# A change to a kernel

A Trainium2 kernel in Tile. Each change is traced through the code before it is run; then its result is given, and at the end why.

## The inputs

From the reference program:

~~~python
D_MODEL = 2048
BATCH = 1
SEQ = 256
DEPTH = 1
CHUNK = 64
EPS = 1e-6
A_HEAD_DIM = 64
A_WIDTH = D_MODEL // 2
A_HEADS = A_WIDTH // A_HEAD_DIM
A_LEFT_CHUNKS = 8
A_BAND = (A_LEFT_CHUNKS + 1) * CHUNK
MAX_REL = 128
N_REL = 2 * MAX_REL + 1
B_WIDTH = D_MODEL - A_WIDTH
B_GROUPS = 8
B_GROUP_DIM = B_WIDTH // B_GROUPS
B_BLOCK = 128
IN_WIDTH = 3 * A_WIDTH + 2 * B_WIDTH
D_FF = 5504
N_MOD = 9
kernel_name = "hybrid_chunk_attn_gmlp_macaron_block"
_first_inputs = setup_inputs
_narrow_inputs = setup_inputs
~~~

The reference program's inputs, by name, type and shape:

~~~text
x: float32 [1, 256, 2048]
c: float32 [1, 2048]
w_ada: float32 [1, 2048, 18432]
b_ada: float32 [1, 18432]
ffn1_pre_g: float32 [1, 2048]
ffn1_post_g: float32 [1, 2048]
ffn1_w_gu: float32 [1, 2048, 11008]
ffn1_w_down: float32 [1, 5504, 2048]
mix_pre_g: float32 [1, 2048]
mix_post_g: float32 [1, 2048]
w_in: float32 [1, 2048, 5120]
rel_bias: float32 [1, 16, 257]
ln_v_g: float32 [1, 1024]
ln_v_b: float32 [1, 1024]
w_s: float32 [1, 8, 128, 128]
b_s: float32 [1, 8, 128]
g_out_a: float32 [1, 1024]
g_out_b: float32 [1, 1024]
w_out: float32 [1, 2048, 2048]
ffn2_pre_g: float32 [1, 2048]
ffn2_post_g: float32 [1, 2048]
ffn2_w_gu: float32 [1, 2048, 11008]
ffn2_w_down: float32 [1, 5504, 2048]
~~~

## The kernel

This version passes the check below.

~~~python
import itertools
import math
from contextlib import ExitStack
import numpy as np
import concourse.bass as bass
import concourse.tile as tile
from concourse import mybir
from concourse.masks import make_identity
from concourse._compat import with_exitstack
F32 = mybir.dt.float32
F32R = mybir.dt.float32r
AF = mybir.ActivationFunctionType
ALU = mybir.AluOpType
AX = mybir.AxisListType
P = 128
D = 2048
KT = D // P
S = 256
NT = S // P
FF = 5504
AW = 1024
HD = 64
GROUPS = 8
EPS = 1e-6
CH = 512
CHUNKS = [(c, min(CH, FF - c)) for c in range(0, FF, CH)]
MAX_REL = 128
MASKED = -1e30
HUGE = 3.0e38
V_PRE = (0, 16, 32)
V_POST = (48, 64, 80)
V_GA, V_GB, V_BS = 96, 104, 112
V_N = 120
SH, SC, GT = (0, 3, 6), (1, 4, 7), (2, 5, 8)
class Lazy:
    def __init__(self, tc, stack, name, bufs, before=None):
        self.args, self.before, self.pool = (tc, stack, name, bufs), before, None
    def tile(self, *args, **kw):
        if self.pool is None:
            if self.before:
                self.before()
            tc, stack, name, bufs = self.args
            self.pool = stack.enter_context(tc.tile_pool(name=name, bufs=bufs))
        return self.pool.tile(*args, **kw)
@with_exitstack
def block_kernel(ctx: ExitStack, tc: tile.TileContext, a: dict, out: bass.AP):
    nc = tc.nc
    PSUM = bass.MemoryType.PSUM
    const = ctx.enter_context(tc.tile_pool(name="const", bufs=1))
    yp = ctx.enter_context(tc.tile_pool(name="yp", bufs=1))
    hp = ctx.enter_context(tc.tile_pool(name="hp", bufs=1))
    wraw = ctx.enter_context(tc.tile_pool(name="wraw", bufs=3))
    wsp = ctx.enter_context(tc.tile_pool(name="wsp", bufs=4))
    adap = ctx.enter_context(tc.tile_pool(name="adap", bufs=2))
    sm = ctx.enter_context(tc.tile_pool(name="sm", bufs=4))
    pmm = ctx.enter_context(tc.tile_pool(name="pmm", bufs=6, space=PSUM))
    ptr = ctx.enter_context(tc.tile_pool(name="ptr", bufs=2, space=PSUM))
    uid = [0]
    def nm(s):
        uid[0] += 1
        return f"{s}_{uid[0]}"
    dr = ctx.enter_context(tc.tile_pool(name="dr", bufs=1, space=bass.MemoryType.DRAM))
    x_dram = dr.tile([S, D], F32, tag="x1", name="x1")
    xp = ctx.enter_context(tc.tile_pool(name="xp", bufs=1))
    def load_x(src):
        res = [xp.tile([P, D], F32, tag=f"x{t}", name=nm(f"x{t}")) for t in range(NT)]
        for t in range(NT):
            nc.sync.dma_start(res[t], src[t * P:(t + 1) * P, :])
        return res
    x = load_x(a["x"])
    c_bc = const.tile([P, D], F32, tag="c_bc", name="c_bc")
    nc.sync.dma_start(c_bc, a["c"].partition_broadcast(P))
    vec = const.tile([P, V_N], F32, tag="vec", name="vec")
    nc.sync.dma_start(vec, a["vec"])
    bada = const.tile([P, 9 * KT], F32, tag="bada", name="bada")
    nc.sync.dma_start(bada, a["b_ada"])
    ident = const.tile([P, P], F32, tag="ident", name="ident")
    make_identity(nc, ident)
    mhalf = const.tile([P, 1], F32, tag="mhalf", name="mhalf")
    nc.gpsimd.memset(mhalf, -0.5)
    mod = const.tile([P, 9 * KT], F32, tag="mod", name="mod")
    gmul = const.tile([P, 3 * KT], F32, tag="gmul", name="gmul")
    warm = sm.tile([P, 1], F32, tag="r", name="warm", bufs=8)
    nc.scalar.activation(warm, mhalf, AF.Silu)
    def mm3(ps, st, mv, start, stop):
        (ah, al), (wh, wl) = st, mv
        nc.tensor.matmul(ps, ah, wh, start=start, stop=False)
        nc.tensor.matmul(ps, ah, wl, start=False, stop=False)
        nc.tensor.matmul(ps, al, wh, start=False, stop=stop)
    def load(src, off, n):
        raw = wraw.tile([P, 2048], F32, tag="raw", name=nm("raw"))
        nc.sync.dma_start(raw[:, :n], src[off:off + P * n].rearrange("(p n) -> p n", p=P))
        return raw
    order = {"ada": (None, 0), "split": []}
    def after(inst, first):
        tc.add_manual_dep(inst.ins, first.ins.name, mybir.DependencyInfo(
            mybir.DependencyClass.NoSync, mybir.DependencyReason.DATA), reason="order")
    slots = {"seq": itertools.repeat(wsp), "hold": None}
    def use_slots(*parts, once=()):
        flat = lambda ps: [p for p, n in ps for _ in range(n)]
        slots["seq"] = itertools.chain(flat(once), itertools.cycle(flat(parts)))
    def slot():
        pool = next(slots["seq"])
        if pool is adap:
            st = adap.tile([P, D], F32R, tag="ada", name=nm("adas"))
            return st[:, :1024], st[:, 1024:]
        return (pool.tile([P, 1024], F32R, tag="hi", name=nm("hi")),
                pool.tile([P, 1024], F32R, tag="lo", name=nm("lo")))
    def split(raw):
        n = raw.shape[1]
        hi, lo = slot()
        i_hi = nc.scalar.copy(hi[:, :n], raw)
        i_lo = nc.vector.tensor_tensor(lo[:, :n], raw, hi[:, :n].bitcast(F32), op=ALU.subtract)
        order["last"] = (i_hi, i_lo)
        if order["split"]:
            on_act, on_dve = order["split"].pop(0)
            after(i_hi, on_act)
            after(i_lo, on_dve)
        return hi, lo
    def new_sums(tag, n):
        sums = sm.tile([P, n + 1], F32, tag=tag, name=nm(tag), bufs=2)
        nc.gpsimd.memset(sums[:, n:n + 1], EPS)
        return sums
    def square(junk, v, sums, i, width):
        return nc.scalar.activation(junk, v, AF.Square, scale=width ** -0.5, accum_out=sums[:, i:i + 1])
    def rstd(sums):
        ms = sm.tile([P, 1], F32, tag="ms", name=nm("ms"))
        nc.vector.tensor_reduce(ms, sums, axis=AX.X, op=ALU.add)
        r = sm.tile([P, 1], F32, tag="r", name=nm("r"), bufs=8)
        nc.gpsimd.tensor_tensor(r, ms, mhalf, op=ALU.pow)
        return r
    ada_queue = [(m, k) for m in (GT[0], SC[1], SH[1], SC[2], SH[2], GT[1], GT[2]) for k in range(KT)]
    def ada_block(m, kt, spare=None):
        if spare:
            st = yp.tile([P, D], F32, tag=spare, name=nm("ada"))
        else:
            st = adap.tile([P, D], F32, tag="ada", name=nm("ada"))
        i = m * KT + kt
        nc.sync.dma_start(st, a["w_ada"][i * P:(i + 1) * P, :])
        inst = nc.vector.tensor_tensor_reduce(
            out=st, in0=st, in1=c_bc, scale=1.0, scalar=bada[:, i:i + 1],
            op0=ALU.mult, op1=ALU.add, accum_out=mod[:, i:i + 1],
        )
        last, n = order["ada"]
        if n:
            after(inst, last)
            order["ada"] = (last, n - 1)
    def gain(i, k0, k1):
        nc.vector.scalar_tensor_tensor(
            out=gmul[:, i * KT + k0:i * KT + k1], in0=mod[:, SC[i] * KT + k0:SC[i] * KT + k1],
            scalar=1.0, in1=vec[:, V_PRE[i] + k0:V_PRE[i] + k1], op0=ALU.add, op1=ALU.mult,
        )
    tick_acc = [0.0, 0.0]
    def tick():
        tick_acc[0] += tick_acc[1]
        while tick_acc[0] >= 1.0:
            tick_acc[0] -= 1.0
            if ada_queue:
                ada_block(*ada_queue.pop(0))
    def flush_ada(m):
        while (m, KT - 1) in ada_queue:
            ada_block(*ada_queue.pop(0))
    def gate(i, factor, gp):
        col = sm.tile([P, KT], F32, tag="gcol", name=nm("gcol"), bufs=1)
        nc.vector.scalar_tensor_tensor(
            out=col, in0=mod[:, GT[i] * KT:(GT[i] + 1) * KT], scalar=factor,
            in1=vec[:, V_POST[i]:V_POST[i] + KT], op0=ALU.mult, op1=ALU.mult,
        )
        ps = ptr.tile([KT, P], F32, tag="tr", name=nm("gps"))
        nc.tensor.transpose(ps, col, ident)
        row = sm.tile([KT, P], F32, tag="xn", name=nm("grow"), bufs=2)
        nc.scalar.copy(row, ps)
        gd = dr.tile([KT, P], F32, tag=f"gd{i}", name=nm("gd"))
        nc.sync.dma_start(gd, row)
        g = gp.tile([P, D], F32, tag="gate", name=nm("gate"))
        nc.sync.dma_start(g, gd[:, :].rearrange("k p -> (k p)").partition_broadcast(P))
        return g
    def new_h():
        return (hp.tile([P, KT, S], F32R, tag="hhi", name=nm("hhi")),
                hp.tile([P, KT, S], F32R, tag="hlo", name=nm("hlo")))
    def split_act(h32, hi, lo):
        i_hi = nc.scalar.copy(hi, h32)
        return i_hi, nc.vector.tensor_tensor(lo, h32, hi.bitcast(F32), op=ALU.subtract)
    def pre(i, x, t, ssq, h):
        hi, lo = h
        r = rstd(ssq)
        ts = slice(t * P, (t + 1) * P)
        dg = sm.tile([P, P], F32, tag="xn", name=nm("dg"), bufs=2)
        nc.vector.tensor_scalar(dg, ident, r, None, op0=ALU.mult)
        for j in range(4):
            ps = ptr.tile([P, 4, P], F32, tag="tr", name=nm("xtp"))
            for q in range(4):
                nc.tensor.matmul(ps[:, q, :], x[t][:, (4 * j + q) * P:(4 * j + q + 1) * P], dg, start=True, stop=True)
            h32 = sm.tile([P, 4, P], F32, tag="h32", name=nm("h32"), bufs=2)
            for q in range(4):
                kt = 4 * j + q
                g1 = gmul[:, i * KT + kt:i * KT + kt + 1]
                s1 = mod[:, SH[i] * KT + kt:SH[i] * KT + kt + 1]
                if q:
                    nc.scalar.activation(h32[:, q, :], ps[:, q, :], AF.Identity, bias=s1, scale=g1)
                else:
                    nc.vector.tensor_scalar(h32[:, q, :], ps[:, q, :], g1, s1, op0=ALU.mult, op1=ALU.add)
            inst = split_act(h32, hi[:, 4 * j:4 * j + 4, ts], lo[:, 4 * j:4 * j + 4, ts])
            if t == 0:
                order["split"] += [inst] * 2
        order["ada"] = (inst[1], 2)
    def y_done(t, n, y, ysq, g, junk, behind=None):
        ns = slice(n * CH, (n + 1) * CH)
        inst = square(junk, y[t][:, ns], ysq[t], n, D)
        if behind:
            after(inst, behind[0])
        r = rstd(ysq[t]) if n == 3 else None
        nc.vector.tensor_tensor(y[t][:, ns], y[t][:, ns], g[:, ns], op=ALU.mult)
        return r
    def new_ysq():
        return [new_sums("ysq", 4) for _ in range(NT)]
    def post(x, t, y, r):
        xsq = new_sums("xsq", 4)
        for j in range(4):
            js = slice(j * CH, (j + 1) * CH)
            i_x = nc.vector.scalar_tensor_tensor(out=x[t][:, js], in0=y[t][:, js], scalar=r, in1=x[t][:, js], op0=ALU.mult, op1=ALU.add)
            junk = sm.tile([P, CH], F32, tag="xn", name=nm("junk"), bufs=2)
            i_sq = square(junk, x[t][:, js], xsq, j, D)
        if t == 0:
            order["split"] += [(i_sq, i_x)] * 2
        return xsq
    LEAD = 8
    def ffn(wgu, wdn, h, avp, ahp, plan, rate, gate_of, finish, lead=(), after_lead=(), ahead=None):
        hi, lo = h
        C = len(CHUNKS)
        ps_of, acc, act_of, stat = {}, {}, {}, {}
        def hst(kt, t):
            return hi[:, kt, t * P:(t + 1) * P], lo[:, kt, t * P:(t + 1) * P]
        def banks(n_tr=0):
            res = [pmm.tile([P, CH], F32, tag="mm", name=nm("gu")) for _ in range(4 - n_tr)]
            res += [ptr.tile([P, CH], F32, tag="tr", name=nm("gu")) for _ in range(n_tr)]
            return [[res[2 * b + t] for t in range(NT)] for b in range(2)]
        def gu_load(c, p):
            off, w = CHUNKS[c]
            return load(wgu, 2 * D * off + p * P * 4 * w, 4 * w)
        def visit(c, p, start, stop, bank_outer=False, raw=None):
            w = CHUNKS[c][1]
            raw = raw or gu_load(c, p)
            tick()
            sp = [split(raw[:, 2 * q * w:2 * (q + 1) * w]) for q in range(2)]
            todo = [(q, b, t) for q in range(2) for b in range(2) for t in range(NT)]
            if bank_outer:
                todo.sort(key=lambda v: (v[1], v[2], v[0]))
            for q, b, t in todo:
                mv = (sp[q][0][:, b * w:(b + 1) * w], sp[q][1][:, b * w:(b + 1) * w])
                mm3(ps_of[c][b][t][:, :w], hst(2 * p + q, t), mv, start and q == 0, stop and q == 1)
        def lead_chunk(c, sp):
            w = CHUNKS[c][1]
            ps_of[c] = banks()
            sp = list(sp)
            def mm(kt, t):
                for b in range(2):
                    mv = (sp[kt][0][:, b * w:(b + 1) * w], sp[kt][1][:, b * w:(b + 1) * w])
                    mm3(ps_of[c][b][t][:, :w], hst(kt, t), mv, kt == 0, kt == KT - 1)
            for kt in range(KT + LEAD):
                if kt < KT and kt >= len(sp):
                    raw = gu_load(c, kt // 2)
                    sp += [split(raw[:, 2 * q * w:2 * (q + 1) * w]) for q in range(2)]
                if kt < KT:
                    mm(kt, 0)
                if kt >= LEAD:
                    mm(kt - LEAD, 1)
        def spill(c):
            if c not in acc:
                if c >= 4:
                    tl = yp.tile([P, D], F32, tag=f"y{c - 4}", name=nm("acc"))
                    acc[c] = [[tl[:, (2 * b + t) * CH:(2 * b + t + 1) * CH] for t in range(NT)] for b in range(2)]
                else:
                    pr = (slots["hold"].tile([P, 1024], F32, tag="hi", name=nm("acc")),
                          slots["hold"].tile([P, 1024], F32, tag="lo", name=nm("acc")))
                    acc[c] = [[pr[b][:, t * CH:(t + 1) * CH] for t in range(NT)] for b in range(2)]
                for b in range(2):
                    for t in range(NT):
                        nc.scalar.copy(acc[c][b][t], ps_of[c][b][t])
            else:
                for b in range(2):
                    for t in range(NT):
                        nc.vector.tensor_tensor(acc[c][b][t], acc[c][b][t], ps_of[c][b][t], op=ALU.add)
            del ps_of[c]
        def act(c):
            w = CHUNKS[c][1]
            res = []
            for t in range(NT):
                gu = [ps_of[c][b][t][:, :w] for b in range(2)]
                if c in acc:
                    for b in range(2):
                        nc.vector.tensor_tensor(acc[c][b][t], acc[c][b][t], gu[b], op=ALU.add)
                    gu = [acc[c][b][t] for b in range(2)]
                av = avp.tile([P, CH], F32, tag="av", name=nm("av"), bufs=2)
                nc.scalar.activation(av[:, :w], gu[0], AF.Silu)
                nc.vector.tensor_tensor(av[:, :w], av[:, :w], gu[1], op=ALU.mult)
                res.append(av)
            act_of[c] = res
            del ps_of[c]
        def trans(c):
            nk = CHUNKS[c][1] // P
            stat[c] = []
            for t in range(NT):
                av = act_of[c][t]
                ps = ptr.tile([P, 4, P], F32, tag="tr", name=nm("atp"))
                for q in range(nk):
                    nc.tensor.transpose(ps[:, q, :], av[:, q * P:(q + 1) * P], ident)
                if c == C - 1:
                    ah, al = (sm.tile([P, 4, P], F32R, tag="h32" if t else "xn", name=nm("aw"), bufs=2) for _ in range(2))
                else:
                    ah = ahp.tile([P, 4, P], F32R, tag=f"ah{t}", name=nm("ah"), bufs=2)
                    al = ahp.tile([P, 4, P], F32R, tag=f"al{t}", name=nm("al"), bufs=2)
                nc.scalar.copy(ah[:, :nk, :], ps[:, :nk, :])
                nc.vector.tensor_tensor(al[:, :nk, :], ps[:, :nk, :], ah[:, :nk, :].bitcast(F32), op=ALU.subtract)
                stat[c].append((ah, al))
        y = []
        def down(cs):
            fresh = not y
            if fresh:
                y.extend(yp.tile([P, D], F32, tag=f"y{t}", name=nm(f"y{t}")) for t in range(NT))
            for n in range(4):
                ns = slice(n * CH, (n + 1) * CH)
                ps = [pmm.tile([P, CH], F32, tag="mm", name=nm("dn")) for _ in range(NT)]
                for c in cs:
                    off, w = CHUNKS[c]
                    nk = w // P
                    raw = load(wdn, D * off + n * P * nk * CH, nk * CH)
                    tick()
                    for k0 in range(0, nk, 2):
                        wh, wl = split(raw[:, k0 * CH:(k0 + 2) * CH])
                        for t in range(NT):
                            for k in range(k0, k0 + 2):
                                s = slice((k - k0) * CH, (k - k0 + 1) * CH)
                                st = (stat[c][t][0][:, k, :], stat[c][t][1][:, k, :])
                                mm3(ps[t], st, (wh[:, s], wl[:, s]), c == cs[0] and k == 0, c == cs[-1] and k == nk - 1)
                for t in range(NT):
                    if fresh:
                        nc.scalar.copy(y[t][:, ns], ps[t])
                    else:
                        nc.vector.tensor_tensor(y[t][:, ns], y[t][:, ns], ps[t], op=ALU.add)
        def down_last(c, g):
            off, w = CHUNKS[c]
            nk = w // P
            ysq = new_ysq()
            blocks = []
            tail = ahead is None
            for i in range(nk):
                raw = load(wdn, D * off + i * P * 2048, 2048)
                tick()
                for q in range(2):
                    wh, wl = split(raw[:, q * 1024:(q + 1) * 1024])
                    blocks += [(wh[:, :CH], wl[:, :CH]), (wh[:, CH:], wl[:, CH:])]
            if not tail:
                ahead()
            def mm(t, n):
                ps = pmm.tile([P, CH], F32, tag="mm", name=nm("dn"))
                for k in range(nk):
                    mm3(ps, (stat[c][t][0][:, k, :], stat[c][t][1][:, k, :]), blocks[n * nk + k], k == 0, k == nk - 1)
                return ps
            def evac(t, n, ps):
                ns = slice(n * CH, (n + 1) * CH)
                nc.vector.tensor_tensor(y[t][:, ns], y[t][:, ns], ps, op=ALU.add)
                return y_done(t, n, y, ysq, g, avp.tile([P, CH], F32, tag="av", name=nm("junk"), bufs=2))
            with tc.high_priority():
                for n in range(4):
                    r = evac(0, n, mm(0, n))
                late = [mm(1, n) for n in range(4)]
                if not tail:
                    finish(0, y, r)
                for n in range(4):
                    r1 = evac(1, n, late[n])
                if tail:
                    finish(0, y, r)
                finish(1, y, r1)
        todo, ready = [], []
        if plan:
            kts, credit = 0, 0.0
            held = plan[0][0]
            first(0)
            raw = gu_load(*plan[0])
            kts = 1
            for v, (c, p) in enumerate(plan):
                while kts < 2 * p + 2:
                    first(kts)
                    kts += 1
                fresh = c not in ps_of
                if fresh:
                    for o in [o for o in ps_of if o != held]:
                        spill(o)
                    ps_of[c] = banks(0 if c == held else 2)
                rest = plan[v + 1:]
                nxt = [d for d, _ in rest if d != held]
                stop = c not in [d for d, _ in rest] or (c != held and nxt and nxt[0] != c)
                visit(c, p, fresh, bool(stop), bank_outer=v > 0, raw=raw)
                raw = None
                credit += 0.2
                while credit >= 1.0:
                    credit -= 1.0
                    if kts < KT:
                        first(kts)
                        kts += 1
                if p == KT // 2 - 1:
                    if ready:
                        trans(ready[-1])
                    act(c)
                    ready.append(c)
            for o in list(ps_of):
                spill(o)
            todo = [c for c in sorted(acc, reverse=True) if c not in ready]
            started = todo + ready
            todo += [c for c in range(C) if c not in started]
        else:
            todo = list(range(C))
        tick_acc[1] = rate if plan else 0.0
        for c in todo:
            if plan and c not in acc and slots["hold"] is not None:
                use_slots((wsp, 4), (slots["hold"], 3))
                slots["hold"] = None
            p0 = max(p for d, p in plan if d == c) + 1 if c in acc else 0
            pm, pe = (p0 + KT // 2) // 2, KT // 2
            if lead and c == 0:
                lead_chunk(0, lead)
                use_slots(*after_lead)
                p0 = pe
            else:
                ps_of[c] = banks()
            for p in range(p0, pe):
                if p == pm:
                    for r in ready:
                        if r not in stat:
                            trans(r)
                visit(c, p, p == p0, p == pe - 1)
            act(c)
            tick_acc[1] = rate
            if c == C - 1:
                g = gate_of()
                tick_acc[1] = 0.0
            if len(ready) == 2:
                down(ready)
                ready = []
            ready.append(c)
        trans(C - 1)
        down_last(C - 1, g)
    h = new_h()
    pts = []
    xsq = [new_sums("xsq", 1) for _ in range(NT)]
    for t in range(NT):
        junk = yp.tile([P, D], F32, tag="y0", name=nm("junk"))
        square(junk, x[t], xsq[t], 0, D)
    nc.scalar.activation(c_bc, c_bc, AF.Silu)
    for t in range(NT):
        r = rstd(xsq[t])
        for j in range(4):
            xn = sm.tile([P, CH], F32, tag="xn", name=nm("xn"), bufs=2)
            nc.vector.tensor_scalar(xn, x[t][:, j * CH:(j + 1) * CH], r, None, op0=ALU.mult)
            if len(pts) < 6:
                ps = pmm.tile([P, 4, P], F32, tag="mm", name=nm("xtp"))
            else:
                ps = ptr.tile([P, 4, P], F32, tag="tr", name=nm("xtp"))
            for q in range(4):
                nc.tensor.transpose(ps[:, q, :], xn[:, q * P:(q + 1) * P], ident)
            pts.append(ps)
    xnT = [xp.tile([P, 8, S], F32, tag=f"x{i}", name=nm("xnT")) for i in range(2)]
    for j in range(4):
        for t in range(NT):
            dst = xnT[j // 2][:, 4 * (j % 2):4 * (j % 2) + 4, t * P:(t + 1) * P]
            if t:
                nc.scalar.copy(dst, pts[4 * t + j])
            else:
                nc.vector.tensor_copy(dst, pts[4 * t + j])
    def first(kt):
        ada_block(SC[0], kt, "y0" if kt == 1 else None)
        ada_block(SH[0], kt, "y1" if kt == 1 else None)
        gain(0, kt, kt + 1)
        h32 = sm.tile([P, S], F32, tag="h32", name=nm("h32"), bufs=2)
        nc.scalar.activation(h32, xnT[kt // 8][:, kt % 8, :], AF.Identity,
                             bias=mod[:, SH[0] * KT + kt:SH[0] * KT + kt + 1], scale=gmul[:, kt:kt + 1])
        split_act(h32, h[0][:, kt, :], h[1][:, kt, :])
    win_off = [0]
    def in_visit():
        raw = load(a["w_in"], win_off[0], 2048)
        win_off[0] += P * 2048
        tick()
        return [split(raw[:, 1024 * q:1024 * (q + 1)]) for q in range(2)]
    PLAN = []
    turn = [4, 5, 3, 2, 1]
    for ps_ in ((0,), (1, 2), (3, 4), (5,)):
        first_two = [(c, p) for p in ps_ for c in ((turn[0], 0) if PLAN else (0, turn[0]))]
        PLAN += first_two + [(c, p) for c in turn[1:] for p in ps_]
        turn = turn[::-1]
    PLAN += [(c, p) for p in (6, 7) for c in (4, 0)]
    wx = ExitStack()
    wx1 = slots["hold"] = wx.enter_context(tc.tile_pool(name="wx1", bufs=3))
    h2, x1, sp1 = [], [], []
    if True:
        avp = wx.enter_context(tc.tile_pool(name="av1", bufs=2))
        gp = wx.enter_context(tc.tile_pool(name="gp1", bufs=1))
        ahs = ExitStack()
        ahp = Lazy(tc, ahs, "ah1", 2)
        def ahead1():
            ahs.close()
            pre = wx.enter_context(tc.tile_pool(name="pre1", bufs=2))
            rest = ((adap, 2), (pre, 2), (wsp, 4), (wx1, 3))
            use_slots(*rest, once=((wx1, 1),) + rest)
            for _ in range(3):
                sp1.extend(in_visit())
        def gate1():
            flush_ada(SH[1])
            gain(1, 0, KT)
            x1.extend(load_x(a["x"]))
            return gate(0, 0.5, gp)
        def finish1(t, y, r):
            if not h2:
                h2.extend(new_h())
            pre(1, x1, t, post(x1, t, y, r), h2)
            nc.sync.dma_start(x_dram[t * P:(t + 1) * P, :], x1[t])
        ffn(a["w_gu1"], a["w_dn1"], h, avp, ahp, PLAN, 0.7, gate1, finish1, ahead=ahead1)
    h = h2
    tick_acc[1] = 0.0
    bt = vec[:, V_BS:V_BS + GROUPS]
    def in_pair(between=(), sp=(), lag=0):
        between = list(between)
        ps = [[pmm.tile([P, CH], F32, tag="mm", name=nm("pj")) for _ in range(NT)] for _ in range(2)]
        sp = list(sp)
        def mm(kt, t, b):
            ts = slice(t * P, (t + 1) * P)
            mv = (sp[kt][0][:, b * CH:(b + 1) * CH], sp[kt][1][:, b * CH:(b + 1) * CH])
            mm3(ps[b][t], (h[0][:, kt, ts], h[1][:, kt, ts]), mv, kt == 0, kt == KT - 1)
        for kt in range(KT + lag):
            if kt < KT and kt >= len(sp):
                sp += in_visit()
            for b in range(2):
                if kt < KT:
                    mm(kt, 0, b)
                if kt >= lag:
                    mm(kt - lag, 1, b)
            if between and kt % 2:
                between.pop(0)()
        return ps
    def merge(rows, m, vcol, t, j):
        ts = slice(t * P, (t + 1) * P)
        tp = ptr.tile([P, 4, P], F32, tag="tr", name=nm("mt"))
        for q in range(4):
            nc.tensor.transpose(tp[:, q, :], rows[:, (4 * j + q) * P:(4 * j + q + 1) * P], ident)
        h32 = sm.tile([P, 4, P], F32, tag="h32", name=nm("h32"), bufs=2)
        nc.vector.tensor_tensor(h32, tp, vec[:, vcol + 4 * j:vcol + 4 * j + 4].unsqueeze(2).to_broadcast([P, 4, P]), op=ALU.mult)
        split_act(h32, m[0][:, 4 * j:4 * j + 4, ts], m[1][:, 4 * j:4 * j + 4, ts])
    pa = in_pair(sp=sp1, lag=LEAD)
    tick_acc[1] = 0.9
    use_slots((wsp, 1))
    wx.close()
    oa = yp.tile([P, NT, AW], F32, tag="y0", name="oa")
    vr = yp.tile([P, 2, NT, CH], F32, tag="y1", name="vr")
    uv = [xp.tile([P, 2, AW], F32, tag=f"x{t}", name=nm("uv")) for t in range(NT)]
    with tc.tile_pool(name="at", bufs=1) as at:
        kz = [at.tile([P, 4, 2, S], F32R, tag=f"kz{i}", name=f"kz{i}") for i in range(2)]
        for i in range(2):
            nc.gpsimd.memset(kz[i][64:128, :, 0, :].bitcast(F32), 0.0)
            nc.gpsimd.memset(kz[i][0:64, :, 1, :].bitcast(F32), 0.0)
        def load_bias(h0):
            bias = at.tile([P, 2, S], F32, tag="bias", name=nm("bias"), bufs=2)
            nc.sync.dma_start(bias, a["rel"][:, h0:h0 + 2, :])
            nc.gpsimd.memset(bias[0:64, :, S - 64:S], MASKED)
            return bias
        def qk_rows(ps, which, t, qt):
            row = at.tile([P, CH], F32, tag="row", name=nm("row"), bufs=2)
            ts = slice(t * P, (t + 1) * P)
            if which == 0:
                nc.scalar.mul(row, ps, 1.0 / math.sqrt(HD))
            else:
                nc.scalar.copy(row, ps)
            tp = ptr.tile([P, 4, P], F32, tag="tr", name=nm("qkt"))
            for q in range(4):
                nc.tensor.transpose(tp[:, q, :], row[:, q * P:(q + 1) * P], ident)
            if which == 0:
                nc.scalar.copy(qt[0][:, :, ts], tp)
                nc.vector.tensor_tensor(qt[1][:, :, ts], tp, qt[0][:, :, ts].bitcast(F32), op=ALU.subtract)
            else:
                for j in range(2):
                    ps_ = slice(64 * j, 64 * j + 64)
                    nc.scalar.copy(kz[0][ps_, :, j, ts], tp[ps_])
                    nc.vector.tensor_tensor(kz[1][ps_, :, j, ts], tp[ps_], kz[0][ps_, :, j, ts].bitcast(F32), op=ALU.subtract)
        def qk(ps):
            qt = [at.tile([P, 4, S], F32R, tag=f"qt{i}", name=nm("qt")) for i in range(2)]
            for which in range(2):
                for t in range(NT):
                    qk_rows(ps[which][t], which, t, qt)
            return qt
        biases = {}
        def attend(gi, qt, pr, t):
            if t == 0:
                biases[pr] = load_bias(gi * 8 + 2 * pr)
            bias = biases[pr]
            nk = P * (t + 1)
            nb = t + 1
            ts = slice(t * P, (t + 1) * P)
            sp = pmm.tile([P, 2, S], F32, tag="mm", name=nm("sp"))
            mm3(sp[:, :, :nk], (qt[0][:, pr, ts], qt[1][:, pr, ts]),
                (kz[0][:, pr, :, :nk], kz[1][:, pr, :, :nk]), True, True)
            sb = at.tile([P, 2, S], F32, tag="sb", name=nm("sb"), bufs=3)
            mx = sm.tile([P, 2], F32, tag="mx", name=nm("mx"))
            sumx = sm.tile([P, 2], F32, tag="sumx", name=nm("sumx"))
            for j in range(2):
                nc.vector.tensor_tensor_reduce(
                    out=sb[:, j, :nk], in0=sp[:, j, :nk], in1=bias[:, j, S - nk:S],
                    scale=-1.0, scalar=HUGE, op0=ALU.add, op1=ALU.min, accum_out=mx[:, j:j + 1],
                )
                nc.scalar.activation(sb[:, j, :nk], sb[:, j, :nk], AF.Exp, bias=mx[:, j:j + 1], scale=-1.0,
                                     accum_out=sumx[:, j:j + 1])
            rs = sm.tile([P, 2], F32, tag="rs", name=nm("rs"))
            nc.vector.reciprocal(rs, sumx)
            pt = ptr.tile([P, 4, P], F32, tag="tr", name=nm("pt"))
            for j in range(2):
                for b in range(nb):
                    nc.tensor.transpose(pt[:, j * nb + b, :], sb[:, j, b * P:(b + 1) * P], ident)
            pts = at.tile([P, 4, P], F32, tag="pts", name=nm("pts"), bufs=2)
            nc.scalar.copy(pts[:, :2 * nb, :], pt[:, :2 * nb, :])
            po = ptr.tile([P, 2, HD], F32, tag="tr", name=nm("po"))
            for j in range(2):
                hc = (2 * pr + j) * HD
                for b in range(nb):
                    nc.tensor.matmul(po[:, j, :], pts[:, j * nb + b, :], vr[:, gi, b, hc:hc + HD],
                                     start=b == 0, stop=b == nb - 1)
            for j in range(2):
                hc = gi * CH + (2 * pr + j) * HD
                nc.vector.tensor_scalar(oa[:, t, hc:hc + HD], po[:, j, :], rs[:, j:j + 1], None, op0=ALU.mult)
        def units(gi, qt):
            return [lambda pr=pr, t=t: attend(gi, qt, pr, t) for pr in range(4) for t in range(NT)]
        qt = qk(pa)
        pb = in_pair()
        for i in range(2):
            for t in range(NT):
                nc.scalar.copy(vr[:, i, t, :], pb[i][t])
        pa = in_pair(units(0, qt))
        qt = qk(pa)
        pb = in_pair(units(1, qt))
    mxs = ExitStack()
    mbp = mxs.enter_context(tc.tile_pool(name="mb", bufs=1))
    m_b = [mbp.tile([P, 8, S], F32R, tag=f"m{i}", name=f"mb{i}") for i in range(2)]
    with tc.tile_pool(name="bp", bufs=1) as bp:
        lng = bp.tile([P, AW], F32, tag="lng", name="lng")
        nc.sync.dma_start(lng, a["ln_v_g"].partition_broadcast(P))
        lnb = bp.tile([P, AW], F32, tag="lnb", name="lnb")
        nc.sync.dma_start(lnb, a["ln_v_b"].partition_broadcast(P))
        wst = bp.tile([P, GROUPS, P], F32, tag="wst", name="wst")
        nc.sync.dma_start(wst, a["w_s"])
        nc.gpsimd.memset(wst[64:128, :, 0:64], 0.0)
        m_a = [bp.tile([P, 8, S], F32R, tag=f"m{i}", name=f"ma{i}") for i in range(2)]
        def norm_v(t):
            v = uv[t][:, 1, :]
            st = sm.tile([P, 2, 6], F32, tag="bst", name=nm("bst"), bufs=2)
            for b in range(2):
                nc.vector.bn_stats(st[:, b, :], v[:, b * CH:(b + 1) * CH])
            mv = sm.tile([P, 2], F32, tag="bmv", name=nm("bmv"), bufs=2)
            nc.vector.bn_aggr(mv, st)
            ve = sm.tile([P, 1], F32, tag="ms", name=nm("ve"))
            nc.vector.tensor_scalar(ve, mv[:, 1:2], EPS, None, op0=ALU.add)
            r = sm.tile([P, 1], F32, tag="r", name=nm("r"), bufs=8)
            nc.gpsimd.tensor_tensor(r, ve, mhalf, op=ALU.pow)
            nc.vector.tensor_scalar(v, v, mv[:, 0:1], r, op0=ALU.subtract, op1=ALU.mult)
            nc.vector.tensor_tensor(v, v, lng, op=ALU.mult)
            nc.vector.tensor_tensor(v, v, lnb, op=ALU.add)
        for t in range(NT):
            for b in range(2):
                nc.scalar.activation(uv[t][:, 1, b * CH:(b + 1) * CH], pb[b][t], AF.Gelu)
        ra, rb = [None] * NT, [None] * NT
        def norm_a(t):
            sq = new_sums("asq", 2)
            for j in range(2):
                junk = sm.tile([P, CH], F32, tag="xn", name=nm("junk"), bufs=2)
                square(junk, oa[:, t, j * CH:(j + 1) * CH], sq, j, AW)
            ra[t] = rstd(sq)
        def merge_a(t, j):
            merge(oa[:, t, :], m_a, V_GA, t, j)
        pu = in_pair([lambda: merge_a(0, 0), lambda: merge_a(0, 1), lambda: merge_a(1, 0), lambda: merge_a(1, 1),
                      lambda: norm_v(0), lambda: norm_v(1), lambda: norm_a(0), lambda: norm_a(1)])
        for t in range(NT):
            for b in range(2):
                nc.scalar.activation(uv[t][:, 0, b * CH:(b + 1) * CH], pu[b][t], AF.Gelu)
        y = [yp.tile([P, D], F32, tag=f"y{t}", name=nm(f"y{t}")) for t in range(NT)]
        def gating(t, j):
            u, v = uv[t][:, 0, :], uv[t][:, 1, :]
            zp = ptr.tile([P, 4, P], F32, tag="tr", name=nm("zp"))
            for q in range(4):
                gi = 4 * j + q
                nc.tensor.matmul(zp[:, q, :], wst[:, gi, :], v[:, gi * P:(gi + 1) * P], start=True, stop=True)
            for q in range(4):
                gi = 4 * j + q
                us = u[:, gi * P:(gi + 1) * P]
                nc.vector.scalar_tensor_tensor(out=us, in0=zp[:, q, :], scalar=bt[:, gi:gi + 1], in1=us, op0=ALU.add, op1=ALU.mult)
        def norm_b(t):
            sq = new_sums("bsq", 1)
            square(uv[t][:, 1, :], uv[t][:, 0, :], sq, 0, AW)
            rb[t] = rstd(sq)
        def merge_b(t, j):
            merge(uv[t][:, 0, :], m_b, V_GB, t, j)
        wo_off = [0]
        def wo_visit():
            raw = load(a["w_out"], wo_off[0], 2048)
            wo_off[0] += P * 2048
            tick()
            return [split(raw[:, 1024 * q:1024 * (q + 1)]) for q in range(2)]
        def wo_mm(ps, m, sp, kt, t):
            for b in range(2):
                mv = (sp[0][:, b * CH:(b + 1) * CH], sp[1][:, b * CH:(b + 1) * CH])
                ts = slice(t * P, (t + 1) * P)
                mm3(ps[b][t], (m[0][:, kt, ts], m[1][:, kt, ts]), mv, kt == 0, kt == 7)
        def wo_banks():
            return [[pmm.tile([P, CH], F32, tag="mm", name=nm("wo")) for _ in range(NT)] for _ in range(2)]
        def out_pair(m, between=()):
            between = list(between)
            ps = wo_banks()
            for kt in range(0, 8, 2):
                sp = wo_visit()
                for q in range(2):
                    for t in range(NT):
                        wo_mm(ps, m, sp[q], kt + q, t)
                for _ in range(2):
                    if between:
                        between.pop(0)()
            return ps
        todo_b = [lambda t=t, j=j: gating(t, j) for t in range(NT) for j in range(2)]
        todo_m = [lambda t=t, j=j: merge_b(t, j) for t in range(NT) for j in range(2)]
        for n2 in range(2):
            ps = out_pair(m_a, (todo_b + todo_m, [lambda: norm_b(0), lambda: norm_b(1)])[n2])
            for t in range(NT):
                for b in range(2):
                    n = 2 * n2 + b
                    nc.scalar.mul(y[t][:, n * CH:(n + 1) * CH], ps[b][t], ra[t])
    x2, h3 = [], []
    wx2 = mxs.enter_context(tc.tile_pool(name="wx2", bufs=3))
    with tc.tile_pool(name="gp2", bufs=1) as gp:
        ysq = new_ysq()
        def evac_b(t, n, ps, behind=None):
            ns = slice(n * CH, (n + 1) * CH)
            inst = nc.vector.scalar_tensor_tensor(out=y[t][:, ns], in0=ps, scalar=rb[t], in1=y[t][:, ns], op0=ALU.mult, op1=ALU.add)
            if behind:
                after(inst, behind[1])
            return y_done(t, n, y, ysq, g, sm.tile([P, CH], F32, tag="xn", name=nm("junk"), bufs=2), behind)
        use_slots((wsp, 4), (wx2, 3))
        tick_acc[1] = 1.5
        ps = out_pair(m_b)
        flush_ada(GT[1])
        tick_acc[1] = 0.0
        gain(2, 0, KT)
        g = gate(1, 1.0, gp)
        use_slots((adap, 1), once=((wsp, 3), (wx2, 3), (wsp, 1)))
        sp = wo_visit() + wo_visit()
        for t in range(NT):
            for b in range(2):
                evac_b(t, b, ps[b][t], order["last"])
        x2.extend(load_x(x_dram))
        ps = wo_banks()
        for kt in range(8):
            if kt >= len(sp):
                sp += wo_visit()
            wo_mm(ps, m_b, sp[kt], kt, 0)
        use_slots((wsp, 1), once=((adap, 1), (wsp, 4)))
        sp3 = []
        for p in range(3):
            raw = load(a["w_gu2"], p * P * 2048, 2048)
            sp3.append((raw, [split(raw[:, 1024 * q:1024 * (q + 1)]) for q in range(2 if p < 2 else 1)]))
        for kt in range(8):
            wo_mm(ps, m_b, sp[kt], kt, 1)
        h3.extend(new_h())
        with tc.high_priority():
            for t in range(NT):
                for b in range(2):
                    r = evac_b(t, 2 + b, ps[b][t])
                pre(2, x2, t, post(x2, t, y, r), h3)
    mxs.close()
    wx3 = ctx.enter_context(tc.tile_pool(name="wx3", bufs=3))
    with ExitStack() as ahs:
        avp = ahs.enter_context(tc.tile_pool(name="av2", bufs=2))
        gp = ahs.enter_context(tc.tile_pool(name="gp3", bufs=1))
        prs = ExitStack()
        pre3 = prs.enter_context(tc.tile_pool(name="pre3", bufs=2))
        ahp = Lazy(tc, ahs, "ah2", 2, prs.close)
        use_slots((wx3, 3), (pre3, 2), (adap, 2), (wsp, 4))
        raw = sp3[2][0]
        lead = [sl for _, sls in sp3 for sl in sls] + [split(raw[:, 1024:])]
        def gate3():
            flush_ada(GT[2])
            return gate(2, 0.5, gp)
        def finish3(t, y, r):
            for j in range(4):
                js = slice(j * CH, (j + 1) * CH)
                nc.vector.scalar_tensor_tensor(out=x2[t][:, js], in0=y[t][:, js], scalar=r, in1=x2[t][:, js], op0=ALU.mult, op1=ALU.add)
                nc.sync.dma_start(out[t * P:(t + 1) * P, js], x2[t][:, js])
        ffn(a["w_gu2"], a["w_dn2"], h3, avp, ahp, None, 0.15, gate3, finish3, lead=lead,
            after_lead=((wx3, 3), (wsp, 4)))
def _flat(units):
    return np.concatenate([np.ascontiguousarray(u).reshape(-1) for u in units])
def _gu(w):
    g, u = w[:, :FF].reshape(KT, P, FF), w[:, FF:].reshape(KT, P, FF)
    units = []
    for c, n in CHUNKS:
        for k in range(0, KT, 2):
            units.append(np.stack([v[k + q, :, c:c + n] for q in range(2) for v in (g, u)], axis=1))
    return _flat(units)
def _down(w):
    units = []
    for c, n in CHUNKS:
        blk = w[c:c + n].reshape(n // P, P, 4, CH)
        if c != CHUNKS[-1][0]:
            units += [blk[:, :, j, :].transpose(1, 0, 2) for j in range(4)]
    seq = [blk[k, :, j, :] for j in range(4) for k in range(n // P)]
    units += [np.stack(seq[i:i + 4], axis=1) for i in range(0, len(seq), 4)]
    return _flat(units)
def _pairs(w, ks, pairs):
    v = w.reshape(-1, P, w.shape[1] // CH, CH)
    return [np.stack([v[k + q, :, c, :] for q in range(2) for c in pr], axis=1)
            for pr in pairs for k in range(ks[0], ks[1], 2)]
def _cols(v):
    return np.asarray(v).reshape(-1, P).T
def kernel(**inputs):
    import concourse.bacc as _bacc
    import concourse.tile as _tile
    from concourse import mybir as _mybir
    from concourse.bass_utils import run_bass_kernel_spmd as _run
    w = {k: np.asarray(v) for k, v in inputs.items()}
    dist = np.clip(P + np.arange(P)[:, None] - np.arange(S)[None, :], -MAX_REL, MAX_REL) + MAX_REL
    arrays = {
        "x": w["x"][0],
        "c": w["c"][0],
        "w_ada": w["w_ada"][0].T,
        "b_ada": _cols(w["b_ada"][0]),
        "vec": np.concatenate([_cols(w[k][0]) for k in (
            "ffn1_pre_g", "mix_pre_g", "ffn2_pre_g", "ffn1_post_g", "mix_post_g", "ffn2_post_g",
            "g_out_a", "g_out_b", "b_s")], axis=1),
        "w_gu1": _gu(w["ffn1_w_gu"][0]),
        "w_dn1": _down(w["ffn1_w_down"][0]),
        "w_in": _flat(_pairs(w["w_in"][0], (0, KT), ((0, 2), (4, 5), (1, 3), (8, 9), (6, 7)))),
        "rel": w["rel_bias"][0][:, dist].transpose(1, 0, 2),
        "ln_v_g": w["ln_v_g"][0],
        "ln_v_b": w["ln_v_b"][0],
        "w_s": w["w_s"][0].transpose(2, 0, 1),
        "w_out": _flat(_pairs(w["w_out"][0], (0, 8), ((0, 1), (2, 3))) + _pairs(w["w_out"][0], (8, 16), ((0, 1), (2, 3)))),
        "w_gu2": _gu(w["ffn2_w_gu"][0]),
        "w_dn2": _down(w["ffn2_w_down"][0]),
    }
    nc = _bacc.Bacc("TRN2", target_bir_lowering=False, num_devices=1)
    feeds, args = {}, {}
    for name, v in arrays.items():
        v = np.ascontiguousarray(v)
        feeds[f"in_{name}_dram"] = v
        args[name] = nc.dram_tensor(f"in_{name}_dram", v.shape, _mybir.dt.from_np(v.dtype), kind="ExternalInput").ap()
    out = nc.dram_tensor("out_0_dram", (S, D), _mybir.dt.float32, kind="ExternalOutput").ap()
    with _tile.TileContext(nc) as tc:
        block_kernel(tc, args, out)
    r = _run(nc, [feeds], core_ids=[0])
    return r.results[0]["out_0_dram"].reshape(1, S, D)
~~~

## The check

Each version is built for the chip and then run in the instruction-level simulator with its race detector on. The run must end, and the outputs must be finite and agree with the reference within bounds. A version can fail by a data race, a semaphore race, a deadlock, NaN or inf, wrong values, a read of memory that it has not written, or a refusal by the build. The simulator fills memory that was never written with NaN and refuses most reads of bytes that still belong to an earlier tile. Tile gives a tile its slot at its first write; tiles of one tag take their slots in the order in which the code first writes them, while other ready work may be reordered; a deadlock over slots is found when the kernel is built.

## Change 1, to the kernel above

~~~diff
--- before.py
+++ after.py
@@ -169,11 +169,11 @@
         ps = ptr.tile([KT, P], F32, tag="tr", name=nm("gps"))
         nc.tensor.transpose(ps, col, ident)
         row = sm.tile([KT, P], F32, tag="xn", name=nm("grow"), bufs=2)
-        nc.scalar.copy(row, ps)
+        nc.gpsimd.tensor_copy(row, ps)
         gd = dr.tile([KT, P], F32, tag=f"gd{i}", name=nm("gd"))
-        nc.sync.dma_start(gd, row)
+        nc.gpsimd.dma_start(gd, row)
         g = gp.tile([P, D], F32, tag="gate", name=nm("gate"))
-        nc.sync.dma_start(g, gd[:, :].rearrange("k p -> (k p)").partition_broadcast(P))
+        nc.gpsimd.dma_start(g, gd[:, :].rearrange("k p -> (k p)").partition_broadcast(P))
         return g
     def new_h():
         return (hp.tile([P, KT, S], F32R, tag="hhi", name=nm("hhi")),
~~~

### Trace

1. The diff has one hunk, inside `gate(i, factor, gp)`, with three altered lines.
   - `nc.scalar.copy(row, ps)` becomes `nc.gpsimd.tensor_copy(row, ps)`. It touches `row`, a `[16, 128]` F32 tile of `sm`, tag "xn", bufs=2, and `ps`, a `[16, 128]` F32 tile of `ptr`, tag "tr".
   - `nc.sync.dma_start(gd, row)` becomes `nc.gpsimd.dma_start(gd, row)`. It touches the DRAM tile `gd{i}` and `row`.
   - The broadcast load of `g` from `gd` moves from the sync queue to the gpsimd queue. It touches `g`, `[128, 2048]` F32, tag "gate".
   - No shape, tag, pool or index changes.

2. Where does `ps` live? The pool is opened by `ptr = ctx.enter_context(tc.tile_pool(name="ptr", bufs=2, space=PSUM))`, and the tile by `ps = ptr.tile([KT, P], F32, tag="tr", name=nm("gps"))`. With KT = 2048 // 128 = 16, it covers 16 partitions of 512 bytes each, inside one 2 KiB bank. Its writer is `nc.tensor.transpose(ps, col, ident)`, and TensorE writes only to PSUM. So `ps` is a PSUM operand beyond doubt.

3. May the new engine read it? The old line ran on ScalarE, which has a PSUM read port. The new line names `nc.gpsimd` explicitly, so this is not an `nc.any` operation for which the builder could choose another engine. The Trainium skill's page "PSUM — Partial Sum Buffer" states that GpSimd has neither a read nor a write path to PSUM, and that any GpSimd operation with a PSUM operand is refused by the compiler back end's verifier ("GPSIMD Instructions cannot access PSUM"). `tensor_copy` on gpsimd with source `ps` is exactly that form. `ps` is a whole static tile.

4. Is the line reached? `gate` is called in `gate1` as `gate(0, 0.5, gp)`, then as `g = gate(1, 1.0, gp)`, then in `gate3` as `gate(2, 0.5, gp)`. In `ffn`, `if c == C - 1: g = gate_of()` runs for c = 10, as 5504 split by 512 gives 11 chunks (ten of 512 and one of 384). The list `todo` must contain 10: in the first call the plan covers only chunks 0 to 5, and `todo += [c for c in range(C) if c not in started]` adds 6 to 10. In the second call `todo = list(range(C))`. So three such instructions are emitted unconditionally, the first within the first feed-forward.

5. Do the other gpsimd operations of the passing code touch PSUM, which would suggest the restriction is not enforced? `nc.gpsimd.memset(mhalf, -0.5)`, the memsets on `sums`, `kz`, `bias`, `wst`, `make_identity(nc, ident)`, `nc.gpsimd.tensor_tensor(r, ms, mhalf, op=ALU.pow)` and the same `pow` on `ve` in `norm_v` all name SBUF tiles from `const`, `sm`, `at` or `bp`. None is evidence of a tolerated PSUM read.

6. Is the store DMA legal on the new queue? It goes from F32 SBUF to F32 DRAM, with neither transpose nor cast. The gpsimd queue is software descriptor generation, which accepts plain copies. `row` is written by the copy first; Tile derives the wait between the compute instruction and the DMA. Nothing fails here.

7. Could the load read `gd` before the store lands? The skill's DMA page says two DMAs on one queue are not ordered and the second needs the completion semaphore of the first. `gd` is a tile of pool `dr`, so the read-after-write is tracked and Tile emits that wait. The source expression rearranges `[16, 128]` to 2048 contiguous elements and broadcasts over 128 partitions; repeating a source is allowed. The destination names each element once, and the load spans 1 MiB. Each `gd{i}` tag is used once, so no slot is reused.

8. Is there a slot cycle? The order of first writes for "xn", "tr" and "gate" is unaltered, because the same statements write them in the same places. The new Pool copy waits only for the transpose and for the "xn" slot. Pool's neighbours, the `pow` in `rstd` and the memset in `new_sums`, do not feed `col`, and a cycle on that queue is unlikely. SBUF space is unchanged.

9. Weighing: the DMA moves close through tile tracking. The copy from PSUM on GpSimd breaks a hardware rule on every schedule, since the operand's memory and engine are both fixed in the source. It is met when the version is built, ahead of any simulated race or value comparison. The forecast is a refusal by the build over an operand that the engine cannot access.

Verdict before the run: the build refuses it (chance of passing: 2 in 100).

### Result

The version was refused by the build.

~~~text
ValueError: I-5149 (InstTensorCopy): ins[0], tensor 'gps_969_5146', is in PSUM, which the Pool engine (nc.gpsimd) cannot read or write, and the compiler refuses it. Issue this instruction on nc.vector or nc.scalar, or give it a tensor in SBUF
  line 517, in block_kernel: ffn(a["w_gu1"], a["w_dn1"], h, avp, ahp, PLAN, 0.7, gate1, finish1, ahead=ahead1)
  line 436, in ffn: g = gate_of()
  line 511, in gate1: return gate(0, 0.5, gp)
  line 172, in gate: nc.gpsimd.tensor_copy(row, ps)
~~~

## Trying a fix

Step 3 found it: the refused InstTensorCopy's ins[0], 'gps_969_5146', is the tile named by `nm("gps")` in `gate`, reached here through `gate1`. The repair must read `ps` on ScalarE or VectorE; the two DMAs can stay on gpsimd.

~~~diff
--- before.py
+++ after.py
@@ -170,5 +170,5 @@
         nc.tensor.transpose(ps, col, ident)
         row = sm.tile([KT, P], F32, tag="xn", name=nm("grow"), bufs=2)
-        nc.gpsimd.tensor_copy(row, ps)
+        nc.scalar.copy(row, ps)
         gd = dr.tile([KT, P], F32, tag=f"gd{i}", name=nm("gd"))
         nc.gpsimd.dma_start(gd, row)
~~~

ScalarE can read PSUM, and this copy is the one of the passing kernel, so the refusal goes. What remains new is the store and the broadcast load on the gpsimd queue: plain F32 copies without cast or transpose, with `gd`, `row` and `g` tracked as tiles. Pool's later `pow` and memsets queue behind their waits, but `col` already has its inputs, so a cycle is unlikely. Space and slot order are unchanged. Chance of passing: 93 in 100.

The patched version passed the check.

The run confirms that the refusal is gone and that both gpsimd DMAs pass with the copy on ScalarE; the patched version was not run on a chip. The patch cures the fault, adds no ordering, and gives up the copy's move to Pool, one of three altered lines. "The repair must read `ps`" holds only while `ps` is kept. `nc.vector.tensor_copy(row, ps)` is another possible mend, not tried.

## Why change 1 failed

The rule that decides the case is that the Pool engine can neither read nor write PSUM. It comes from the message and equally from the Trainium skill's PSUM page. Before the change, `nc.scalar.copy(row, ps)` protected these lines: ScalarE read the PSUM tile, and everything downstream saw only `row` in SBUF, which a DMA on any queue may read.

On a chip. The build refuses this version, so no program exists and nothing reaches a chip.

The trace in hindsight. The forecast was right. Step 3 decided it, and steps 2 and 4 supply the operand's memory and the proof that the call is reached. What steps 6 and 7 say about the moved DMAs could not be tested in the failing version, which was never simulated. The patched version keeps both DMAs on gpsimd and passes, which settles for the check that the queue and the store-to-load order hold, and that step 8's slot cycle does not arise from them.

To carry over. When an instruction is moved to `nc.gpsimd`, look up the pool of every operand: a tile from a pool opened with `space=PSUM` makes the instruction illegal there, while a plain DMA between SBUF and DRAM, without transpose, may be moved if its descriptors fit the SBUF carveout of the Pool queue.
